# A change to a kernel

A Trainium2 kernel in Tile. Each change is traced through the code before it is run; then its result is given, and at the end why.

## The inputs

From the reference program:

~~~python
D_MODEL = 1024
BATCH = 1
SEQ = 256
DEPTH = 2
HEAD_DIM = 64
N_HEADS_MIX = 4
W_MIX = N_HEADS_MIX * HEAD_DIM
N_MIXERS = 4
QBLK = 128
ROPE_THETA = 500000.0
ROPE_DIMS = HEAD_DIM // 4
EPS = 1e-6
NEG = -1e30
BIG = 1e30
NSA_CMP_LEN = 32
NSA_CMP_STRIDE = 16
NSA_CMP_HIDDEN = 2 * HEAD_DIM
NSA_SEL_LEN = 64
NSA_TOPN = 16
NSA_WINDOW = 512
DIL_CONFIGS = ((128, 1), (512, 4), (2048, 16))
FOX_BIAS_INIT = 2.0
D_FF = 2816
N_EXPERTS = 8
TOP_K = 2
N_DENSE_LAYERS = (DEPTH + 1) // 2
N_MOE_LAYERS = DEPTH // 2
IN_SIZES = (W_MIX, 6 * HEAD_DIM, 3 * N_HEADS_MIX, 3 * W_MIX, 3 * W_MIX, 3 * W_MIX, N_HEADS_MIX, N_MIXERS * D_MODEL)
IN_COLS = sum(IN_SIZES)
POS_OFFSET_MAX = 4096
kernel_name = 'hybrid_nsa_dilated_stickbreak_fox_moe'
~~~

The reference program's inputs, by name, type and shape:

~~~text
x: float32 [1, 256, 1024]
c: float32 [1, 1024]
positions: int32 [1, 256]
w_ada: float32 [2, 1024, 6144]
b_ada: float32 [2, 6144]
norm_mix: float32 [2, 1024]
norm_ffn: float32 [2, 1024]
w_in: float32 [2, 1024, 7056]
qk_gain: float32 [2, 8, 64]
nsa_pe_k: float32 [2, 32, 64]
nsa_pe_v: float32 [2, 32, 64]
nsa_ck_w1: float32 [2, 2048, 128]
nsa_ck_w2: float32 [2, 128, 64]
nsa_cv_w1: float32 [2, 2048, 128]
nsa_cv_w2: float32 [2, 128, 64]
fox_bias: float32 [2, 4]
w_branch: float32 [2, 4, 256, 1024]
w_out: float32 [2, 1024, 1024]
ffn_w1: float32 [1, 1024, 2816]
ffn_w3: float32 [1, 1024, 2816]
ffn_w2: float32 [1, 2816, 1024]
router_w: float32 [1, 1024, 8]
moe_w1: float32 [1, 8, 1024, 2816]
moe_w3: float32 [1, 8, 1024, 2816]
moe_w2: float32 [1, 8, 2816, 1024]
~~~

## The kernel

This version passes the check below. Parts that the changes do not touch are left out, as marked.

~~~python
import math
from collections import deque
from contextlib import ExitStack
import numpy as np
import concourse.bass as bass
import concourse.tile as tile
from concourse import mybir
from concourse._compat import with_exitstack
F32 = mybir.dt.float32
F32R = mybir.dt.float32r
I32 = mybir.dt.int32
U32 = mybir.dt.uint32
# ... lines 13 to 33 left out
for _n, _w in (("aq", 256), ("akv", 384), ("ag", 12), ("b", 768), ("c", 768), ("d", 768), ("df", 4), ("mg", 4096)):
    _IN_OFF[_n] = _o
    _o += _w
def _cols():
# ... lines 38 to 48 left out
    mg = []
    for m in ORDER:
        mg += r(o["mg"] + m * D, D)
    return np.array(feat + tok + mg)
# ... lines 53 to 96 left out
class Stream:
    def __init__(self, nc, plan):
# ... lines 99 to 102 left out
        self.index = {}
        self.pieces = []
        self.first = {}
        for ci, (key, ap, split) in enumerate(plan):
            assert key not in self.index, key
            self.index[key] = ci
# ... lines 109 to 112 left out
        self.done = {}
# ... lines 114 to 120 left out
    def add_slots(self, pool, names, last=None):
        for n in names:
            self.limit[n] = len(self.plan) if last is None else self.index[last]
# ... lines 124 to 149 left out
    def ensure(self, upto):
        nc = self.nc
        while self.nsplit < min(upto, len(self.pieces)):
# ... lines 153 to 163 left out
            self.done[self.nsplit] = (wh[:, :hn], wl[:, :hn])
# ... lines 165 to 167 left out
    def presplit(self, key, n=2):
        self.ensure(self.first[self.index[key]] + n)
    def halves(self, key):
        p = self.first[self.index[key]]
        self.need(self.index[key])
        for h in range(2):
            self.ensure(p + h + 1 + self.look)
            yield self.done.pop(p + h)
    def both(self, key):
        p = self.first[self.index[key]]
        self.need(self.index[key])
        self.ensure(p + 1 + self.look)
        return self.done.pop(p), self.done.pop(p + 1)
    def raw(self, key):
        t, n, _ = self.loaded[self.index[key]]
        return t[:, :n]
    def raw_done(self, key):
        self._release(self.index[key])
# ... lines 186 to 191 left out
    def add(self, gen, first=False):
        self.threads.insert(0 if first else len(self.threads), [gen, 0.0, None])
# ... lines 194 to 250 left out
class Ring:
    def __init__(self, n):
        self.n, self.head, self.tail = n, 0, 0
        self.back = set()
    def take(self, k, ticket):
        if self.head + k - self.tail > self.n:
            return False
        ticket[0] = range(self.head, self.head + k)
        self.head += k
        return True
    def give(self, ticket):
        self.back.update(ticket[0])
        while self.tail in self.back:
            self.back.remove(self.tail)
            self.tail += 1
@with_exitstack
def trunk(ctx, tc, A):
    nc = tc.nc
    pe, dv, sc, gp, sy = nc.tensor, nc.vector, nc.scalar, nc.gpsimd, nc.sync
    ctx.enter_context(tc.manual_schedule())
    cpool = ctx.enter_context(tc.tile_pool(name="cpool", bufs=1))
    rpool = ctx.enter_context(tc.tile_pool(name="rpool", bufs=1))
    wpool = ctx.enter_context(tc.tile_pool(name="wpool", bufs=1))
    sm = ctx.enter_context(tc.tile_pool(name="sm", bufs=2))
    psx = ctx.enter_context(tc.tile_pool(name="psx", bufs=3, space=PSUM))
    psm = ctx.enter_context(tc.tile_pool(name="psm", bufs=2, space=PSUM))
    pst = ctx.enter_context(tc.tile_pool(name="pst", bufs=2, space=PSUM))
    psa = ctx.enter_context(tc.tile_pool(name="psa", bufs=1, space=PSUM))
    def bank(pool, name, tag):
        return pool.tile([P, 512], F32, name=name, tag=tag)
    px = lambda name: bank(psx, name, "x")
    pm = lambda name: bank(psm, name, "m")
    pt = lambda name: bank(pst, name, "t")
    pa = lambda name: bank(psa, name, "a")
    def acc_banks(name):
        return [px(f"{name}{b}") for b in range(3)] + [pa(f"{name}3")]
    plan = []
    def ko(w):
        return w.rearrange("(k p) n -> p k n", p=P)
    def add(key, ap, split=True):
        plan.append((key, ap, split))
    def add_item(it):
        k, l = it[0], it[1]
        if k == "ada":
            add(it, ko(A["w_ada"][l, it[3] * 256:(it[3] + 1) * 256, it[2] * D:(it[2] + 1) * D]), False)
        elif k == "in":
            add(it, A["w_in_tail"][l] if it[2] == 11 else A["w_in"][l, it[2]])
        elif k == "mg":
            add(it, A["w_in"][l, 11 + it[2]])
        elif k == "br":
            add(it, ko(A["w_branch"][l, ORDER[it[2]]]))
        elif k == "cw":
            add(it, A["nsa_ck_w1" if it[2] == 0 else "nsa_cv_w1"][l].rearrange("(j p) n -> p j n", p=P), False)
        elif k == "wo":
            add(it, ko(A["w_out"][l, it[2] * 256:(it[2] + 1) * 256]))
        elif k in ("w1", "w3"):
            add(it, A["ffn_" + k][0, it[2]])
        elif k == "w2":
            add(it, ko(A["ffn_w2"][0, it[2] * 256:(it[2] + 1) * 256]))
        elif k in ("e1", "e3"):
            add(it, A["moe_w1" if k == "e1" else "moe_w3"][0, l, it[2]])
        elif k == "e2":
            add(it, ko(A["moe_w2"][0, l, it[2] * 256:(it[2] + 1) * 256]))
    def seg(l, s):
        return [("ada", l, s, j) for j in range(4)]
    def with_lag(up, down):
        out = []
        for i, u in enumerate(up):
            out += list(u)
            if i:
                out.append(down[i - 1])
        return out + [down[-1]]
    mixf = {}
    for l in range(L):
        mg = [("mg", l, j) for j in range(16)]
        br = [("br", l, j) for j in range(4)]
        f = mg[0:6] + [br[0]] + mg[6:10] + [br[1]] + mg[10:14] + [br[2]] + mg[14:16] + [br[3]]
        if l == 0:
            for i, e in enumerate(seg(0, 2) + seg(0, 4) + seg(0, 3) + seg(0, 5)):
                f.insert(1 + 2 * i, e)
        mixf[l] = f
    ffn_items = with_lag([(("w1", 0, j), ("w3", 0, j)) for j in range(NF)], [("w2", 0, j) for j in range(NF)])
    pairs = [(e, j) for e in range(NE) for j in range(NF)]
    moe_items = with_lag([(("e1", e, j), ("e3", e, j)) for e, j in pairs], [("e2", e, j) for e, j in pairs])
    order = seg(0, 1) + seg(0, 0)
    spread = []
    for s_ in (1, 0, 2, 4, 3, 5):
# ... lines 338 to 345 stand in the diff
                order.append(it)
                if i and spread:
                    order.append(spread.pop(0))
        else:
            order += moe_items
    for it in order:
        add_item(it)
    st = Stream(nc, plan)
    NSLOT, NWH = 4, 3
    st.wtags = [(wpool, str(i)) for i in range(NWH)]
    st.look = NWH - 1
    cst = cpool.tile([P, NCST], F32, name="cst")
    cT = cpool.tile([P, KD], F32, name="cT")
    xT = cpool.tile([P, KD, S], F32, name="xT")
    bada = cpool.tile([P, L, 48], F32, name="bada")
    nrm = cpool.tile([P, 2, L, KD], F32, name="nrm")
    posi = cpool.tile([P, 2], I32, name="posi")
    pe_t = cpool.tile([P, L, 2, 16], F32, name="pe_t")
    cw2 = cpool.tile([P, L, 2, DH], F32, name="cw2")
    foxb = cpool.tile([P, L, NH], F32, name="foxb")
    sy.dma_start(cT, A["c"])
    st.add_slots(rpool, ["r0", "r1"])
    sy.dma_start(xT, A["x"])
    sy.dma_start(cst, A["cst"])
    st.add_slots(rpool, [f"r{i}" for i in range(2, NSLOT)])
    sc.dma_start(bada, A["b_ada"])
    sc.dma_start(nrm[:, 0], A["norm_mix"])
    sc.dma_start(nrm[:, 1], A["norm_ffn"])
    sc.dma_start(posi, A["positions"])
    def C(n, a=0, b=None):
        o, w = CST[n]
        return cst[:, o + a:o + (w if b is None else b)]
    ident = C("ident")
    idr = cpool.tile([P, P], F32R, name="idr")
    def rsqrt(y, t, a):
        dv.tensor_scalar(t.bitcast(I32), a.bitcast(I32), 1, None, op0=OP.logical_shift_right)
        dv.tensor_scalar(y.bitcast(I32), t.bitcast(I32), -1.0, float(0x5F3759DF), op0=OP.mult, op1=OP.add)
        for _ in range(3):
            dv.scalar_tensor_tensor(t, y, -0.5, y, op0=OP.mult, op1=OP.mult)
            dv.tensor_tensor(t, t, a, op=OP.mult)
            dv.scalar_tensor_tensor(y, t, 1.5, y, op0=OP.add, op1=OP.mult)
    def mm3(out, ah, al, bh, bl, start, stop):
        pe.matmul(out, ah, bh, start=start, stop=False)
        pe.matmul(out, ah, bl, start=False, stop=False)
        pe.matmul(out, al, bh, start=False, stop=stop)
    cact = cpool.tile([P, KD], F32, name="cact")
    sc.activation(cact, cT, AF.Tanh, scale=0.5)
    dv.scalar_tensor_tensor(cact, cact, 1.0, cT, op0=OP.add, op1=OP.mult)
    dv.tensor_scalar(cact, cact, 0.5, None, op0=OP.mult)
    for l in range(L):
        sc.dma_start(pe_t[:, l, 0], A["nsa_pe_k"][l])
        sc.dma_start(pe_t[:, l, 1], A["nsa_pe_v"][l])
        sc.dma_start(cw2[:, l, 0], A["nsa_ck_w2"][l])
        sc.dma_start(cw2[:, l, 1], A["nsa_cv_w2"][l])
        sc.dma_start(foxb[:, l], A["fox_bias"][l].partition_broadcast(P))
    mod = {}
    ada_ps = {}
    def ada_step(key):
        _, l, s, j = key
        w = st.raw(key).rearrange("p (k n) -> p k n", k=2)
        if j == 0:
            if "open" not in ada_ps:
                ada_ps["open"] = pa(f"ada{l}{s}")
                ada_ps["n"] = 0
            ada_ps[(l, s)] = (ada_ps["open"], ada_ps["n"])
            ada_ps["n"] += 1
        ps, half = ada_ps[(l, s)]
        for k in range(2):
            kk = 2 * j + k
            for g in range(4):
                pe.matmul(ps[32 * g:32 * (g + 1), half * 256:(half + 1) * 256],
                          cact[:, kk:kk + 1].to_broadcast([P, 32]), w[:, k, g * 256:(g + 1) * 256],
                          start=(kk == 0), stop=(kk == KD - 1), tile_position=(0, 32 * g))
        st.raw_done(key)
    def ada_fin(l, s):
        ps, half = ada_ps.pop((l, s))
        if "open" in ada_ps:
            ada_ps.pop("open")
# ... lines 424 to 433 left out
    def ada_thread(l, segs):
        for s in segs:
            ac = sm.tile([P, D], F32, name=f"adacc{l}{s}", tag="adacc", bufs=1)
            for j in range(4):
                key = ("ada", l, s, j)
                yield lambda: st.arrive.get(st.index[key], 1e9) <= wv.pe + 1.0 or wv.stuck
# ... lines 440 to 494 left out
        def feed(self, d):
            sq = sm.tile([P, S], F32, name=f"sq{self.tag}{d}", tag="sq")
            sc.activation(sq, xT[:, d, :], AF.Square)
            if d == 0:
                self.ps = pt(f"nps{self.tag}")
            self._sum(sq, d == 0, d == KD - 1)
        def finish(self, l, which):
            a = sm.tile([P, 2], F32, name="na", tag="na")
            y = sm.tile([P, 2], F32, name="ny", tag="ny")
            t = sm.tile([P, 2], F32, name="nt", tag="nt")
            dv.tensor_scalar(a, self.ps[:, 0:2], 1.0 / D, EPS, op0=OP.mult, op1=OP.add)
            rsqrt(y, t, a)
            rb = pt(f"nrb{self.tag}")
            for i in range(2):
                pe.matmul(rb[:, i * P:(i + 1) * P], y[:, i:i + 1].to_broadcast([P, P]), ident, start=True, stop=True)
            s = 0 if which == 0 else 3
            g1 = sm.tile([P, KD], F32, name="g1", tag="g1")
            dv.scalar_tensor_tensor(g1, mod[(l, s + 1)], 1.0, nrm[:, which, l], op0=OP.add, op1=OP.mult)
            sh = mod[(l, s)]
            def first(d):
                u = sm.tile([P, S], F32, name=f"u{self.tag}{d}", tag="nu", bufs=3)
                dv.scalar_tensor_tensor(u, xT[:, d, :], g1[:, d:d + 1], rb[:, :S], op0=OP.mult, op1=OP.mult)
                sc.activation(hh[:, d, :], u, AF.Identity, bias=sh[:, d:d + 1])
                return u
            us = [first(0)]
            for d in range(KD):
                if d + 1 < KD:
                    us.append(first(d + 1))
                dv.scalar_tensor_tensor(hl[:, d, :], us[d], sh[:, d:d + 1], hh[:, d, :].bitcast(F32),
                                        op0=OP.add, op1=OP.subtract)
    wv = Weave()
    def need(ci):
        wv.until(lambda: ci < st.nload)
        wv.pe = max(wv.pe, st.arrive[ci] - 2.6 * st.look)
    st.need = need
    st.clock = lambda: max(wv.pe, wv.dv)
    HALF = 2.62
    SPLIT_D, SPLIT_A = 1.14, 0.95
    cd = lambda n: 0.13 + 1.04e-3 * n
    ca = lambda n: 0.2 + 0.83e-3 * n
    def feat_chunk(key, ps, evac=(0, 0)):
        for h, (wh, wl) in enumerate(st.halves(key)):
            whv = wh.rearrange("p (k n) -> p k n", k=4)
            wlv = wl.rearrange("p (k n) -> p k n", k=4)
            for t in range(2):
                for k in range(4):
                    kk = h * 4 + k
                    mm3(ps[:, t * S:(t + 1) * S], whv[:, k, t * P:(t + 1) * P], wlv[:, k, t * P:(t + 1) * P],
                        hh[:, kk, :], hl[:, kk, :], start=(kk == 0 and t == 0), stop=(kk == KD - 1 and t == 1))
            if h == 0:
                wv.main(HALF, SPLIT_D, SPLIT_A)
    def tok_chunk(key, ps, n):
        for h, (wh, wl) in enumerate(st.halves(key)):
            whv = wh.rearrange("p (k n) -> p k n", k=4)
            wlv = wl.rearrange("p (k n) -> p k n", k=4)
            for i in range(2):
                for k in range(4):
                    kk = h * 4 + k
                    mm3(ps[:, i * 256:i * 256 + n], hh[:, kk, i * P:(i + 1) * P], hl[:, kk, i * P:(i + 1) * P],
                        whv[:, k, :], wlv[:, k, :], start=(kk == 0 and i == 0), stop=(kk == KD - 1 and i == 1))
            if h == 0:
                wv.main(HALF, SPLIT_D, SPLIT_A)
    def acc_chunk(key, ps4, xh, xl, first, last):
        for h, (wh, wl) in enumerate(st.halves(key)):
            for d in range(KD):
                mm3(ps4[d // 2][:, (d % 2) * S:(d % 2 + 1) * S], wh[:, d * P:(d + 1) * P], wl[:, d * P:(d + 1) * P],
                    xh[h], xl[h], start=(first and h == 0 and d % 2 == 0), stop=(last and h == 1 and d % 2 == 1))
            wv.main(HALF, SPLIT_D, SPLIT_A)
    def mixer(l, mb, mp):
        qk = mp.tile([P, 2, NQK], F32, name="qk")
        vt = mp.tile([P, 2, NV], F32, name="vt")
        gain = mp.tile([P, 8, DH], F32, name="gain")
        sc.dma_start(gain, A["qk_gain"][l].partition_broadcast(P))
        cqT = mp.tile([P, 2, S], F32, name="cqT", tag="qT0")
        ckT = mp.tile([P, 2, 2, S], F32, name="ckT", tag="kT0")
        ss = mp.tile([P, 2, 23], F32, name="ss")
        merged = mb.tile([P, KD, S], F32, name="merged")
        gate = mp.tile([P, 2, 12], F32, name="gate")
        g3 = gate.rearrange("p i (h g) -> p i h g", g=3)
        G, oT, TP, cm = {}, {}, {}, {}
        done = set()
        has = lambda *ks: (lambda: all(k in done for k in ks))
        rx, rP, rT, rO = Ring(3), Ring(2), Ring(2), Ring(2)
        rq0, rq1 = Ring(1), Ring(1)
        def evac_tok(ps, c0, n):
            v = ps.rearrange("p (i n) -> p i n", i=2)
            a, b = c0, c0 + n
            if a < NQK:
                e = min(b, NQK)
                dv.tensor_copy(qk[:, :, a:e], v[:, :, 0:e - a])
                sq = mp.tile([P, 2, 256], F32, name="qsq", tag="t2k", bufs=2)
                sc.activation(sq[:, :, 0:e - a], v[:, :, 0:e - a], AF.Square)
                dv.reduce_sum(ss[:, :, a // DH:e // DH],
                              sq[:, :, 0:e - a].rearrange("p i (h d) -> p i h d", d=DH), axis=AX.X)
            if b > NQK:
                s0 = max(a, NQK)
                sc.activation(vt[:, :, s0 - NQK:b - NQK], v[:, :, s0 - a:b - a], AF.Copy)
        def norm_heads(h0, h1, rows):
            n = h1 - h0
            a = mp.tile([P, 2, 8], F32, name="ha", tag="ha", bufs=2)
            y = mp.tile([P, 2, 8], F32, name="hy", tag="hy", bufs=2)
            t = mp.tile([P, 2, 8], F32, name="ht", tag="ht", bufs=2)
            av, yv, tv = a[:, :, 0:n], y[:, :, 0:n], t[:, :, 0:n]
            dv.tensor_scalar(av, ss[:, :, h0:h1], 1.0 / DH, EPS, op0=OP.mult, op1=OP.add)
            rsqrt(yv, tv, av)
            yield (2.4, 0, 0)
            q = qk[:, :, h0 * DH:h1 * DH].rearrange("p i (h d) -> p i h d", d=DH)
            dv.tensor_tensor(q, q, yv[:, :, :, None].to_broadcast([P, 2, n, DH]), op=OP.mult)
            yield (cd(n * 128), 0, 0)
            for (r0, r1, gi) in rows:
                q = qk[:, :, r0 * DH:r1 * DH].rearrange("p i (h d) -> p i h d", d=DH)
                dv.tensor_tensor(q, q, gain[:, gi:gi + 1, :][:, None].to_broadcast([P, 2, r1 - r0, DH]), op=OP.mult)
                yield (cd((r1 - r0) * 128), 0, 0)
        def rope(h0, h1):
            n = h1 - h0
            v = qk[:, :, h0 * DH:h1 * DH].rearrange("p i (h d) -> p i h d", d=DH)
            x1, x2 = v[:, :, :, 0:8], v[:, :, :, 8:16]
            ts = [mp.tile([P, 2, 8, 8], F32, name=f"rp{j}", tag=f"rp{j}", bufs=1) for j in range(4)]
            t = [x[:, :, 0:n, :] for x in ts]
            cb = cos[:, :, None, :].to_broadcast([P, 2, n, 8])
            sb = sin[:, :, None, :].to_broadcast([P, 2, n, 8])
            dv.tensor_tensor(t[0], x1, cb, op=OP.mult)
            dv.tensor_tensor(t[1], x2, sb, op=OP.mult)
            dv.tensor_tensor(t[2], x2, cb, op=OP.mult)
            yield (3 * cd(16 * n), 0, 0)
            dv.tensor_tensor(t[3], x1, sb, op=OP.mult)
            dv.tensor_tensor(x1, t[0], t[1], op=OP.subtract)
            dv.tensor_tensor(x2, t[2], t[3], op=OP.add)
            yield (3 * cd(16 * n) + 0.3, 0, 0)
        def transp(name, srcs, tag):
            n = len(srcs)
            ps = pt("ps" + name)
            for j, f in enumerate(srcs):
                for i in range(2):
                    pe.transpose(ps[:, j * S + i * P:j * S + (i + 1) * P], f(i), ident)
            t = mp.tile([P, n, S], F32, name=name, tag=tag)
            sc.activation(t, ps[:, :n * S], AF.Copy)
            TP[name] = t
            return (0, ca(n * S), n * 0.43)
        def key_blocks(t, ps):
            gp.memset(t, 0.0)
            for j in range(2):
                r = slice(j * DH, (j + 1) * DH)
                sc.activation(t[r, :, j, :], ps[r, :].rearrange("p (a k) -> p a k", a=2), AF.Copy)
        def transp_k(name, srcs, tag):
            ps = pt("ps" + name)
            for j, f in enumerate(srcs):
                for i in range(2):
                    pe.transpose(ps[:, j * S + i * P:j * S + (i + 1) * P], f(i), ident)
            t = mp.tile([P, 2, 2, S], F32, name=name, tag=tag)
            key_blocks(t, ps)
            TP[name] = t
            return (0, 2 * ca(512), 0.86)
        def pair(c0):
            return lambda i: qk[:, i, c0:c0 + P]
        def dup(src, c0):
            def f(i):
                t = mp.tile([P, 2, DH], F32, name=f"dup{c0}_{i}", tag="dup", bufs=4)
                gp.tensor_copy(t, src[:, i, c0:c0 + DH][:, None, :].to_broadcast([P, 2, DH]))
                return t.rearrange("p a d -> p (a d)")
            return f
        def scores(name, q, k, kshared=None):
            tk = [None]
            yield lambda: rx.take(3, tk)
            s0 = px(name + "s0")
# ... lines 660 to 669 left out
        def softmax(name, m0, m1, gate=None, out=None):
            s0, s1, tk = cm.pop("S" + name)
            if out is None:
                kp = [None]
                yield lambda: rP.take(1, kp)
# ... lines 675 to 691 left out
            for a in range(2):
# ... lines 693 to 695 left out
                if a == 1:
                    rx.give(tk)
# ... lines 698 to 702 left out
            if gate is not None:
                s2 = su.rearrange("p (i h) -> p i h", i=2)
                dv.tensor_tensor(s2, s2, gate, op=OP.mult)
# ... lines 706 to 712 left out
        def stick(name):
            s0, s1, tk = cm.pop("S" + name)
            ku, kp = [None], [None]
            yield lambda: rP.take(1, ku)
            yield lambda: rP.take(1, kp)
            U = mp.tile([P, 1552], F32, name="U" + name, tag="Pm", bufs=2)
            Pm = mp.tile([P, 1552], F32, name="P" + name, tag="Pm", bufs=2)
            t0 = Pm[:, 0:512].rearrange("p (h k) -> p h k", h=NH)
            t1 = Pm[:, 512:1536].rearrange("p (h k) -> p h k", h=NH)
            u0 = U[:, 0:516].rearrange("p (h k) -> p h k", h=NH)
            u1 = U[:, 516:1544].rearrange("p (h k) -> p h k", h=NH)
            gp.memset(u0[:, :, P:P + 1], 1.0)
            gp.memset(u1[:, :, S:S + 1], 1.0)
            sc.activation(t0, s0.rearrange("p (h k) -> p h k", h=NH), AF.Tanh, scale=0.0625)
            yield (0, ca(512), 0)
            for a in range(2):
                sc.activation(t1[:, 2 * a:2 * a + 2, :], s1[a].rearrange("p (h k) -> p h k", h=2), AF.Tanh, scale=0.0625)
                yield (0, ca(512), 0)
            rx.give(tk)
            Mb = C("M")[:, None, :].to_broadcast([P, NH, P])
            zb = C("zero", 0, 1)
            for t, u, w in ((t0, u0, P), (t1, u1, S)):
                dv.tensor_scalar(u[:, :, 0:w], t, -0.5, 0.5, op0=OP.mult, op1=OP.add)
                dv.tensor_tensor(u[:, :, w - P:w], u[:, :, w - P:w], Mb, op=OP.max)
                yield (cd(512) + cd(4 * w) * 0.6, 0, 0)
                for h in range(NH):
                    dv.tensor_tensor_scan(u[:, h, 0:w][:, ::-1], u[:, h, 0:w][:, ::-1], zb.to_broadcast([P, w]), 1.0,
                                          op0=OP.mult, op1=OP.add)
                    if h % 2:
                        yield (2 * cd(w), 0, 0)
                for a in range(2):
                    hs = slice(2 * a, 2 * a + 2)
                    dv.tensor_tensor(t[:, hs], u[:, hs, 1:w + 1], u[:, hs, 0:w], op=OP.subtract)
                yield (2 * cd(2 * w), 0, 0)
            rP.give(ku)
            cm["P" + name] = (t0, t1, kp)
        def pT(name):
            p0, p1, kp = cm.pop("P" + name)
            kt = [None]
            yield lambda: rT.take(1, kt)
            yield "sync"
            t = mp.tile([P, 1536], F32, name="T" + name, tag="PT", bufs=2)
            for a in range(2):
                ps = pt(f"t{name}{a}")
                for b in range(2):
                    h = 2 * a + b
                    pe.transpose(ps[:, b * S:b * S + P], p0[:, h, :], ident)
                    pe.transpose(ps[:, b * S + P:b * S + S], p1[:, h, 0:P], ident)
                sc.activation(t[:, a * 512:(a + 1) * 512], ps, AF.Copy)
                yield (0, ca(512), 0.86)
            ps = pt(f"t{name}2")
            for h in range(NH):
                pe.transpose(ps[:, h * P:(h + 1) * P], p1[:, h, P:S], ident)
            sc.activation(t[:, 1024:1536], ps, AF.Copy)
            rP.give(kp)
            yield (0, ca(512), 0.86)
            cm["T" + name] = (t[:, 0:1024].rearrange("p (h q) -> p h q", h=NH),
                              t[:, 1024:1536].rearrange("p (h q) -> p h q", h=NH), kt)
        def pv(mi, name, parts, extra=None):
            ko_ = [None]
            yield lambda: rO.take(1, ko_)
            yield "sync"
            ps = pt("o" + name)
            n_mm = 0
            for p in range(2):
                for i in range(2):
                    for j in range(2):
                        h = 2 * p + j
                        out = ps[j * DH:(j + 1) * DH, p * S + i * P:p * S + (i + 1) * P]
                        ops = []
                        for (t0, t1, _), v in parts:
                            ops.append((v(0, h), t0[:, h, i * P:(i + 1) * P]))
                            if i:
                                ops.append((v(1, h), t1[:, h, :]))
                        if extra is not None:
                            ops.append(extra(h, i))
                        for n, (lh, rh) in enumerate(ops):
                            pe.matmul(out, lh, rh, start=(n == 0), stop=(n == len(ops) - 1), tile_position=(0, j * DH))
                        n_mm += len(ops)
            for (_, _, kt), _ in parts:
                rT.give(kt)
            oh = mb.tile([P, 512], F32R, name="oh" + name, tag="oh", bufs=2)
            ol = mb.tile([P, 512], F32R, name="ol" + name, tag="ol", bufs=2)
            sc.activation(oh, ps, AF.Copy)
            dv.tensor_tensor(ol, ps, oh.bitcast(F32), op=OP.subtract)
            oT[mi] = (oh, ol, ko_)
            yield (cd(512), ca(512), n_mm * 0.11)
        def compress_in():
            dk, dvv = dup(qk, C_KC), dup(vt, V_VC)
            ins = [dk(0), dk(1), dvv(0), dvv(1)]
            yield (1.0, 0, 0)
            yield "sync"
            ps = pt("cin")
            for i in range(4):
                pe.transpose(ps[:, i * P:(i + 1) * P], ins[i], ident)
            for kv in range(2):
                blk = mp.tile([P, 16, 32], F32, name=f"blk{kv}")
                gp.memset(blk, 0.0)
                v = ps[:, kv * S:(kv + 1) * S].rearrange("p (c j r) -> p c j r", c=16, j=8)
                for par in range(2):
                    r = slice(par * DH, (par + 1) * DH)
                    for jh in range(2):
                        dv.tensor_tensor(blk[r, jh * 8:jh * 8 + 8, 0:15],
                                         v[r, jh:jh + 15, :, par].rearrange("p c j -> p j c"),
                                         pe_t[r, l, kv, jh * 8:jh * 8 + 8][:, :, None].to_broadcast([DH, 8, 15]),
                                         op=OP.add)
                cm[("blk", kv)] = blk
            yield (8 * 0.3, 0, 0.86)
        def compress_hidden(kv):
            w = st.raw(("cw", l, kv)).rearrange("p (j n) -> p j n", j=16)
            blk = cm[("blk", kv)]
            ps = pt(f"ch{kv}")
            for r in range(4):
                for g in range(4):
                    j = 4 * r + g
                    pe.matmul(ps[32 * g:32 * (g + 1), 0:P], blk[:, j, :], w[:, j, :], start=(r == 0), stop=(r == 3),
                              tile_position=(0, 32 * g))
            st.raw_done(("cw", l, kv))
            t = mp.tile([P, P], F32, name=f"chs{kv}", tag="chs", bufs=2)
            dv.tensor_copy(t, ps[:, 0:P])
            cm[("hid", kv)] = t
            return (cd(128), 0, 0.9)
        def compress_out():
            ps = pt("ch2")
            for kv in range(2):
                pe.matmul(ps[:, kv * 32:(kv + 1) * 32], cm[("hid", kv)], C("sel"), start=True, stop=True)
            x = mp.tile([P, 64], F32, name="gx", tag="gx", bufs=1)
            y = mp.tile([P, 64], F32, name="gy", tag="gy", bufs=1)
            dv.tensor_copy(x, ps[:, 0:64])
            dv.tensor_tensor(y, x, x, op=OP.mult)
            dv.tensor_scalar(y, y, 0.044715, 1.0, op0=OP.mult, op1=OP.add)
            dv.tensor_tensor(y, y, x, op=OP.mult)
            yield (1.0, 0, 0.45)
            sc.activation(y, y, AF.Tanh, scale=math.sqrt(2 / math.pi))
            yield (0, 0.3, 0)
            dv.scalar_tensor_tensor(y, y, 1.0, x, op0=OP.add, op1=OP.mult)
            gb = mp.tile([P, 6, 32], F32, name="gb")
            dv.tensor_scalar(gb[:, 0, :], y[:, 0:32], 0.5, None, op0=OP.mult)
            dv.tensor_scalar(gb[:, 2:6, :], y[:, 32:64][:, None, :].to_broadcast([P, 4, 32]), 0.5, None, op0=OP.mult)
            w2d = mp.tile([P, 2, DH], F32, name="w2d")
            gp.tensor_copy(w2d, cw2[:, l, 0][:, None, :].to_broadcast([P, 2, DH]))
            yield (0.8, 0, 0)
            yield "sync"
            ps = pt("ckv")
            pe.matmul(ps[:, 0:32], w2d.rearrange("p a d -> p (a d)"), gb[:, 0, :], start=True, stop=True)
            pe.matmul(ps[:, 64:128], gb[:, 2:6, :].rearrange("p a c -> p (a c)"), cw2[:, l, 1], start=True, stop=True)
            kc = mp.tile([P, 2, 32], F32, name="ckc")
            vc = mp.tile([P, NH, DH], F32, name="cvc")
            gp.memset(kc, 0.0)
            gp.memset(vc, 0.0)
            for j in range(2):
                sc.activation(kc[j * DH:(j + 1) * DH, j, :], ps[j * DH:(j + 1) * DH, 0:32], AF.Copy)
            for h in range(NH):
                sc.activation(vc[32 * h:32 * (h + 1), h, :], ps[32 * h:32 * (h + 1), 64:128], AF.Copy)
            cm["kc"], cm["vc"] = kc, vc
            yield (0, 6 * 0.25, 0.45)
        def cmp_attn():
            kc, q = cm["kc"], TP["anr"]
            tk = [None]
            yield lambda: rx.take(1, tk)
            yield "sync"
            ps = px("cs")
            for i in range(2):
                for p in range(2):
                    o = (i * 4 + 2 * p) * 32
                    pe.matmul(ps[:, o:o + 64], q[:, p, i * P:(i + 1) * P], kc, start=True, stop=True)
            pc = mp.tile([P, 2, NH, 32], F32, name="pc")
            for i in range(2):
                dv.scalar_tensor_tensor(pc[:, i], ps[:, i * P:(i + 1) * P].rearrange("p (h k) -> p h k", h=NH), 0.125,
                                        C("cmask", i * 32, i * 32 + 32)[:, None, :].to_broadcast([P, NH, 32]),
                                        op0=OP.mult, op1=OP.add)
            rx.give(tk)
            mx = mp.tile([P, 8], F32, name="cmx", tag="cmx", bufs=2)
            su = mp.tile([P, 8], F32, name="csu", tag="csu", bufs=2)
            f = pc.rearrange("p i h k -> p (i h) k")
            dv.tensor_reduce(mx, f, axis=AX.X, op=OP.max)
            dv.tensor_tensor(f, f, mx[:, :, None].to_broadcast([P, 8, 32]), op=OP.subtract)
# ... lines 890 to 909 left out
        def fox():
# ... lines 911 to 916 left out
            sc.activation(y, y, AF.Exp, scale=-1.0)
            sc.activation(y, y, AF.Ln, bias=1.0)
            yield (0, 3.2, 0)
            dv.tensor_scalar(x, x, 0.0, None, op0=OP.min)
            dv.tensor_tensor(lf, y, x, op=OP.subtract)
            yield (0.4, 0, 0)
            kp = [None]
            yield lambda: rP.take(1, kp)
            yield "sync"
            FBt = mp.tile([P, 1552], F32, name="FB", tag="Pm", bufs=2)
            FB = FBt[:, 0:1536].rearrange("p (h k) -> p h k", h=NH)
            for a in range(2):
                ps = pt(f"fb{a}")
                for b in range(2):
                    h = 2 * a + b
                    o = b * S
                    pe.matmul(ps[:, o:o + P], lf[:, 0, h:h + 1].to_broadcast([P, P]), C("U"), start=True, stop=True)
                    pe.matmul(ps[:, o + P:o + S], lf[:, 0, h:h + 1].to_broadcast([P, P]), C("ones"), start=True,
                              stop=False)
                    pe.matmul(ps[:, o + P:o + S], lf[:, 1, h:h + 1].to_broadcast([P, P]), C("U"), start=False, stop=True)
                v = ps.rearrange("p (b k) -> p b k", b=2)
                Cb = C("C")[:, None, :].to_broadcast([P, 2, P])
                f = FB[:, 2 * a:2 * a + 2, :]
                dv.tensor_tensor(f[:, :, 0:P], v[:, :, 0:P], Cb, op=OP.add)
                sc.activation(f[:, :, P:S], v[:, :, 0:P], AF.Copy)
                dv.tensor_tensor(f[:, :, S:384], v[:, :, P:S], Cb, op=OP.add)
                yield (2 * cd(256), ca(256), 1.3)
            cm["FB"] = (FB, kp)
        def caus0():
            return C("C")[:, None, :].to_broadcast([P, NH, P])
        def caus1(a):
            o = CST["zero"][0]
            return cst[:, o:o + S][:, None, :].to_broadcast([P, 2, S])
        def vv(c0, shared=False):
            return lambda kt, h: vt[:, kt, c0 + (0 if shared else h * DH):c0 + (0 if shared else h * DH) + DH]
        def unit_c():
            yield has("ck")
            yield "sync"
            yield from scores("c", cqT, ckT)
            rq0.give(cm["rq0c"])
            yield from stick("c")
            yield from pT("c")
            yield has("in10")
            yield from pv(0, "c", [(cm["Tc"], vv(V_C))])
        def unit_b():
            yield has("in3")
            yield from norm_heads(0, 8, [(0, 4, 4), (4, 8, 5)])
            yield from rope(0, 8)
            tk = [None]
            yield lambda: rq1.take(1, tk)
            yield "sync"
            yield transp("bq", [pair(C_BQ), pair(C_BQ + P)], "qT1")
            yield transp_k("bk", [pair(C_BK), pair(C_BK + P)], "kT1")
            yield "sync"
            yield from scores("b", TP["bq"], TP["bk"])
            rq1.give(tk)
            yield from softmax("b", C("ln0")[:, None, :].to_broadcast([P, NH, P]),
                               lambda a: C("ln1")[:, None, :].to_broadcast([P, 2, S]))
            yield from pT("b")
            yield has("in9")
            yield from pv(1, "b", [(cm["Tb"], vv(V_B))])
        def unit_d():
            yield has("in7")
            yield from norm_heads(15, 23, [(15, 19, 6), (19, 23, 7)])
            tk = [None]
            yield lambda: rq0.take(1, tk)
            yield "sync"
            yield transp("dq", [pair(C_DQ), pair(C_DQ + P)], "qT0")
            yield transp_k("dk", [pair(C_DK), pair(C_DK + P)], "kT0")
            yield has("in11")
            yield from fox()
            yield "sync"
            yield from scores("d", TP["dq"], TP["dk"])
            rq0.give(tk)
            FB, kp = cm["FB"]
            yield from softmax("d", FB[:, :, 0:P], lambda a: FB[:, 2 * a:2 * a + 2, P:384], out=(FB, kp))
            yield from pT("d")
            yield from pv(2, "d", [(cm["Td"], vv(V_D))])
# ... lines 995 to 1000 stand in the diff
            dks, dkw = dup(qk, C_KS), dup(qk, C_KW)
            tk = [None]
            yield lambda: rq1.take(1, tk)
            ks = [dks(0), dks(1), dkw(0), dkw(1)]
            yield (1.0, 0, 0)
            yield "sync"
            yield transp("ar", [pair(C_AQ), pair(C_AQ + P)], "qT1")
            yield transp_k("kk", [lambda i: ks[i], lambda i: ks[2 + i]], "kT1")
            yield has("in11")
            sc.activation(gate, vt[:, :, V_AG:V_AG + 12], AF.Tanh, scale=0.5)
            dv.tensor_scalar(gate, gate, 0.5, 0.5, op0=OP.mult, op1=OP.add)
            yield (0.3, 0.3, 0)
            done.add("gate")
            yield "sync"
            yield from scores("s", TP["ar"], TP["kk"], 0)
            yield from softmax("s", caus0(), caus1, g3[:, :, :, 1])
            yield "sync"
            yield from scores("w", TP["ar"], TP["kk"], 1)
            rq1.give(tk)
            yield from pT("s")
            yield from softmax("w", caus0(), caus1, g3[:, :, :, 2])
            yield from pT("w")
# ... lines 1023 to 1030 stand in the diff
            yield compress_hidden(0)
# ... lines 1032 to 1044 stand in the diff
        ps = pm("pcq")
        feat_chunk(("in", l, 0), ps)
        sc.activation(cqT, ps, AF.Copy)
        wv.main(HALF, SPLIT_D, SPLIT_A + ca(512))
        ps = pm("pck")
        feat_chunk(("in", l, 1), ps)
        key_blocks(ckT, ps)
        done.add("ck")
        wv.main(HALF, SPLIT_D, SPLIT_A + 2 * ca(512))
        for j in range(10):
            c0 = j * 256
            n = min(256, NTOK - c0)
            ps = pm(f"pt{j}")
            tok_chunk(("in", l, 2 + j), ps, n)
            evac_tok(ps, c0, n)
            done.add(f"in{2 + j}")
            wv.main(HALF, SPLIT_D + (2 * cd(512) if c0 < NQK else 0), SPLIT_A + ca(512))
        for it in mixf[l]:
            if it[0] == "ada":
                wv.pump()
            elif it[0] == "mg":
                ps = pm(f"mg{it[2]}")
                feat_chunk(it, ps)
                g = mp.tile([P, 512], F32, name=f"G{it[2]}", tag="G", bufs=6)
                sc.activation(g, ps, AF.Tanh, scale=0.5)
                G[it[2]] = g
                wv.main(HALF, SPLIT_D, SPLIT_A + ca(512))
            else:
                mi = it[2]
                wv.until(lambda: mi in oT)
                oh, ol, kt = oT.pop(mi)
                w01 = st.both(it)
                for b in range(4):
                    ps = pm(f"br{mi}{b}")
                    for t in range(2):
                        d = 2 * b + t
                        for h in range(2):
                            mm3(ps[:, t * S:(t + 1) * S], w01[h][0][:, d * P:(d + 1) * P],
                                w01[h][1][:, d * P:(d + 1) * P], oh[:, h * S:(h + 1) * S], ol[:, h * S:(h + 1) * S],
                                start=(t == 0 and h == 0), stop=(t == 1 and h == 1))
                    g = G.pop(mi * 4 + b)
                    mv = merged[:, 2 * b:2 * b + 2, :].rearrange("p a t -> p (a t)")
                    if mi == 0:
                        dv.scalar_tensor_tensor(mv, g, 1.0, ps, op0=OP.add, op1=OP.mult)
                    else:
                        t2 = mp.tile([P, 512], F32, name="brt", tag="t2k", bufs=2)
                        dv.scalar_tensor_tensor(t2, g, 1.0, ps, op0=OP.add, op1=OP.mult)
                        gp.tensor_tensor(mv, mv, t2, op=OP.add)
                    if b == 3:
                        rO.give(kt)
                    wv.main(1.31, SPLIT_D / 2 + cd(512) + 0.4, SPLIT_A / 2)
        return merged
    def out_proj(l, mb, merged, norm_next):
        banks = acc_banks(f"wo{l}")
        for j in range(4):
            mh = mb.tile([P, 512], F32R, name=f"mh{j}", tag="oh", bufs=2)
            ml = mb.tile([P, 512], F32R, name=f"ml{j}", tag="ol", bufs=2)
            mv = merged[:, 2 * j:2 * j + 2, :].rearrange("p a t -> p (a t)")
            sc.activation(mh, mv, AF.Copy, scale=0.5)
            dv.scalar_tensor_tensor(ml, mv, 0.5, mh.bitcast(F32), op0=OP.mult, op1=OP.subtract)
            acc_chunk(("wo", l, j), banks, [mh[:, 0:S], mh[:, S:512]], [ml[:, 0:S], ml[:, S:512]], j == 0, j == 3)
        residual(banks, mod[(l, 2)], norm_next)
    def residual(banks, g, norm_next):
        for d in range(KD):
            dv.scalar_tensor_tensor(xT[:, d, :], banks[d // 2][:, (d % 2) * S:(d % 2 + 1) * S], g[:, d:d + 1],
                                    xT[:, d, :], op0=OP.mult, op1=OP.add)
            norm_next.feed(d)
    def ffn(fp, norm_next):
        banks = acc_banks("f2")
        acts = {}
        wv.dv = wv.ac = wv.pe
        wv.add(ada_thread(1, (1, 0, 2, 4, 3, 5)), True)
        st.add_slots(fp, [f"f{i}" for i in range(8)], ("w2", 0, NF - 1))
        def up(j):
            pA = pm(f"fa{j}")
            feat_chunk(("w1", 0, j), pA)
            s = fp.tile([P, 512], F32, name=f"fs{j}", tag="fs", bufs=2)
            sc.activation(s, pA, AF.Silu)
            wv.main(HALF, SPLIT_D, SPLIT_A + ca(512))
# ... lines 1124 to 1143 left out
    def moe(fp):
# ... lines 1145 to 1273 left out
        def flip_act(e, j):
            a = acts.pop((e, j))
            p2 = pt(f"at{e}_{j}")
# ... lines 1277 to 1385 left out
    for l in range(L):
        nf = Norm(f"f{l}")
        first = ("w1", 0, 0) if l == 0 else ("e1", 0, 0)
        with ExitStack() as bc:
            mb = bc.enter_context(tc.tile_pool(name=f"mixb{l}", bufs=1))
            with ExitStack() as mc:
                mp = mc.enter_context(tc.tile_pool(name=f"mix{l}", bufs=1))
# ... lines 1393 to 1460 left out
~~~

## The check

Each version is built for the chip and then run in the instruction-level simulator with its race detector on. The run must end, and the outputs must be finite and agree with the reference within bounds. A version can fail by a data race, a semaphore race, a deadlock, NaN or inf, wrong values, a read of memory that it has not written, or a refusal by the build. The simulator fills memory that was never written with NaN and refuses most reads of bytes that still belong to an earlier tile. Tile gives a tile its slot at its first write; tiles of one tag take their slots in the order in which the code first writes them, while other ready work may be reordered; a deadlock over slots is found when the kernel is built.

## Change 1, to the kernel above

~~~diff
--- before.py
+++ after.py
@@ -338,8 +338,7 @@
         spread += seg(1, s_)
     for l in range(L):
         f = list(mixf[l])
-        at = f.index(("mg", l, 5))
-        f[at:at] = [("cw", l, 0), ("cw", l, 1)]
+        f[1:1] = [("cw", l, 0), ("cw", l, 1)]
         order += [("in", l, j) for j in range(12)] + f + [("wo", l, j) for j in range(4)]
         if l == 0:
             for i, it in enumerate(ffn_items):
@@ -995,6 +994,7 @@
         def unit_a():
             yield has("in5")
             yield from norm_heads(8, 15, [(8, 12, 0), (12, 13, 2), (13, 14, 3), (14, 15, 1)])
+            done.add("kc")
             yield "sync"
             yield transp("anr", [pair(C_AQ), pair(C_AQ + P)], "anr")
             yield from rope(8, 14)
@@ -1023,8 +1023,7 @@
             yield lambda: "pcT" in cm
             yield from pv(3, "a", [(cm["Ts"], vv(V_VS, True)), (cm["Tw"], vv(V_VW, True))], cmp_extra)
         def unit_cmp():
-            yield has("in7", "gate")
-            yield lambda: "anr" in TP
+            yield has("in7", "kc")
             yield from compress_in()
             yield lambda: st.arrive.get(st.index[("cw", l, 1)], 1e9) <= wv.pe or wv.stuck
             yield "sync"
@@ -1032,13 +1031,15 @@
             yield compress_hidden(1)
             yield "sync"
             yield from compress_out()
+            yield lambda: "anr" in TP
+            yield has("gate")
             yield "sync"
             yield from cmp_attn()
         tk0 = [None]
         rq0.take(1, tk0)
         cm["rq0c"] = tk0
         wv.dv = wv.ac = wv.pe
-        for u in (unit_c, unit_b, unit_d, unit_a, unit_cmp):
+        for u in (unit_cmp, unit_c, unit_b, unit_d, unit_a):
             wv.add(u())
         if l == 0:
             wv.add(ada_thread(0, (2, 4, 3, 5)), True)
~~~

### Trace

1. Hunks in order.
   - Plan: `f[1:1]` puts both `cw` items straight after `("mg", l, 0)` instead of before `("mg", l, 5)`. This touches the ring `r0..r3`.
   - `unit_a`: `done.add("kc")` is set after `norm_heads(8, 15, ...)`.
   - `unit_cmp`: the entry wait goes from in7 + gate + anr to in7 + kc. It touches tags `dup`, `blk*` and `t`.
   - `unit_cmp`: the waits for anr and gate move to just before `cmp_attn`.
   - `unit_cmp` becomes the first of the five threads.

2. Plan positions. For l=0, `mixf[0]` begins mg0, ada, mg1, ada. The new order is mg0, cw0, cw1, ada, mg1. The old one had mg4, ada, cw0, cw1, mg5. Both put three unsplit items between two split ones in four slots. The mixer iterates `mixf[l]`, which holds no cw, so its loop is unchanged. Each key still enters the plan once.

3. Can cw hold slots while main waits for mg1 or mg2? The slots return through `st.raw_done(("cw", l, kv))`, which now needs in7, kc and `compress_in`. kc needs in5 and DVE work only, with no ring ticket. Main has finished in11 before mg0, so no needed event lies behind mg1. `need` uses `wv.until`, which lets the threads run. The old gate chain was longer: it went through `rq1` and unit_b's scores.

4. Could `wv.stuck` let `st.raw(("cw", l, 0))` run before the load? The unit can now sit at that wait from in7 on. The Stream and Weave bodies are left out. The in-chunks release slots through their own splits, and no printed line shows a stall there. Nothing is concluded from the unseen lines.

5. Is head 14 final at kc? `rows` ends with (14, 15, 1), and the flag follows the whole generator. `rope(8, 14)` stops before head 14, so `dup(qk, C_KC)` gets the same unrotated value as before. This read closes.

6. Is V_VC written by in7? The old gate implied in11, so this matters. NQK is 23*64 = 1472. in7 is j=5, columns 1280 to 1536, so `evac_tok` fills vt 0..64 by then. in9 reaches 576, in10 832, in11 976. `_cols` and the V_ constants are left out. The waits fit three 64-wide parts first, then B 192..448 (in9), C 448..704 (in10) and D 704..960 (in11). The unit's own `has("in7", ...)` has a purpose only if vc is the first part, because kc is already covered by in5. The printed evidence favours 0..64 but does not prove it.

7. Tag `dup`, bufs=4. `compress_in` writes four tiles and so does unit_a (`dks`, `dkw`). Formerly gate ordered cmp after the `kk` transposes. Could they now cross? A cycle arises if one unit's copies come first and the other's transposes come first on PE. After kc, unit_a still has a sync, anr, rope and `rq1.take`, held by unit_b until its scores are written. cmp needs only one yield and one sync, and it stands first of the five units. If kc follows in7, cmp's copies and transposes come first. The bad order is unit_a's copies before in7 with cmp overtaking. That needs unit_b's norm, rope, transposes and scores (which also need unit_c's `rx`), and unit_a's rope, all within the few chunks before in7. It looks unlikely, but no printed line excludes it.

8. PSUM tag `t`: `cin`, `ch*`, `ch2` and `ckv` are each allocated, filled and evacuated between yields, so no tile is held open across another unit. `chs` has two slots for two tiles. `gx` and `gy` serve one unit.

9. `cmp_attn`: gate and `TP["anr"]` are awaited immediately before it. It takes one `rx` ticket and scores take all three, so psx first writes keep ticket order. cmp gives its ticket back without needing another, and no cycle forms.

10. `rP` for unit_c: `stick` takes two tickets. unit_b's softmax comes after `rx` is given, when c holds both. c, b, d and a keep their mutual order.

11. Operands: `compress_in`, `compress_hidden` and `compress_out` are unedited, so engines and memories stay as they were. GpSimd reads only SBUF (`qk`, `vt`, `cw2`), consistent with the Trainium skill's PSUM page, which denies it PSUM. Tile orders vt's ScalarE writes before the GpSimd reads issued later.

12. Weighing. The riskiest new access is the early `dup(vt, V_VC)`, closed by in7 if vc occupies vt 0..64. Next is the shared `dup` tag, where a crossing would be a build-time deadlock. Neither is shown to fail, and every other moved wait is restored before its use. The forecast is a pass, with deadlock the main alternative.

Verdict before the run: it passes the check (chance of passing: 71 in 100).

### Result

The version deadlocked.

~~~text
DeadlockException: Deadlock detected!
Tile dup896_0_2368 (needed by I-2369, InstTensorCopy from kernel.py::652) is waiting for a slot of tag 'dup' of pool 'mix0' (bufs=4); all of that tag's slots are held by dup768_0_2279, dup768_1_2281, dup832_0_2283, dup832_1_2285.
Tile raw53_2462 (needed by I-2463, InstDMACopy from kernel.py::141) is waiting for a slot of tag 'r3' of pool 'rpool' (bufs=1); all of that tag's slots are held by raw52_2435.
If the tiles on a line above must be live at the same time, raise bufs= for their tag or give some of them another tag.
  line 1457, in kernel: with tile.TileContext(nc) as tc:
~~~

## Trying a fix

Step 7 found this crossing. `unit_a` holds all four `dup` slots (dup768_*, dup832_*) before its `kk` transposes, when `compress_in` first writes dup896_0. The `r3` line is likely a consequence. A repair can keep each unit's copies and transposes together; a ticket does so without more SBUF.

~~~diff
--- before.py
+++ after.py
@@ -575,5 +575,5 @@
         has = lambda *ks: (lambda: all(k in done for k in ks))
         rx, rP, rT, rO = Ring(3), Ring(2), Ring(2), Ring(2)
-        rq0, rq1 = Ring(1), Ring(1)
+        rq0, rq1, rD = Ring(1), Ring(1), Ring(1)
         def evac_tok(ps, c0, n):
             v = ps.rearrange("p (i n) -> p i n", i=2)
@@ -799,4 +799,6 @@
         def compress_in():
             dk, dvv = dup(qk, C_KC), dup(vt, V_VC)
+            kd = [None]
+            yield lambda: rD.take(1, kd)
             ins = [dk(0), dk(1), dvv(0), dvv(1)]
             yield (1.0, 0, 0)
@@ -805,4 +807,5 @@
             for i in range(4):
                 pe.transpose(ps[:, i * P:(i + 1) * P], ins[i], ident)
+            rD.give(kd)
             for kv in range(2):
                 blk = mp.tile([P, 16, 32], F32, name=f"blk{kv}")
@@ -1002,4 +1005,6 @@
             tk = [None]
             yield lambda: rq1.take(1, tk)
+            kd = [None]
+            yield lambda: rD.take(1, kd)
             ks = [dks(0), dks(1), dkw(0), dkw(1)]
             yield (1.0, 0, 0)
@@ -1007,4 +1012,5 @@
             yield transp("ar", [pair(C_AQ), pair(C_AQ + P)], "qT1")
             yield transp_k("kk", [lambda i: ks[i], lambda i: ks[2 + i]], "kT1")
+            rD.give(kd)
             yield has("in11")
             sc.activation(gate, vt[:, :, V_AG:V_AG + 12], AF.Tanh, scale=0.5)
~~~

The one-place ring `rD` lets only one unit write its four `dup` tiles until its transposes stand in the program, so each slot's release precedes the next first write. `unit_a` takes it after `rq1`, and neither unit waits for another ticket while holding it, so no ring cycle forms. No space is added. The remaining risk is a second fault around the `cw` slots or `V_VC` in left-out lines. Chance of passing: 85 in 100.

The patched version passed the check.

The run confirms that making the two groups of `dup` copies exclusive removes the deadlock; the patched version was not run on a chip. That no second fault lay behind the `r3` line fits its reading as a consequence, but does not trace it. The patch cures the fault, adds no tile and keeps every part of the change. It gives up interleaving the two groups, and `unit_a` returns its ticket only when resumed after the `kk` yield.

## Why change 1 failed

The deciding rule, from the message and the code, is that a tile's first write must not wait for slots whose freeing reads can themselves run only after that write. Likely the `cin` transposes were also written ahead of the `kk` transposes on the in-order PE queue; the message does not name that pair.

Before the change, `has("in7", "gate")` kept the groups apart, since `done.add("gate")` follows the `kk` transposes.

On a chip. The build stops while the instructions are being ordered, so no program exists and nothing reaches a chip.

The trace in hindsight. Step 7 described the crossing, as "unit_a's copies before in7 with cmp overtaking", and then set it aside as one that "looks unlikely", while admitting that "no printed line excludes it". It assumed that thread position and chunk timing keep the two groups apart. Neither is a wait. Its sentence "If kc follows in7, cmp's copies and transposes come first" is unsupported for the same reason. Tying the bad order to in7 was unsupported too: if `raw53` is plan item 53, its load, written fewer than 100 numbers after `dup896_0_2368`, shows that main was by then far past in7, which is plan item 15.

The printed code showed the gap. `rq1` is never taken by `unit_cmp`, `kc` is added before `unit_a`'s copies, and three yields stand between those copies and the `kk` transposes. The removed `"gate"` was the only entry wait of `unit_cmp` that is set after those transposes.

Step 12's "every other moved wait is restored before its use" holds for the data uses only: the gate wait returns before `cmp_attn`, but its second job, ordering `compress_in` after `kk`, is not restored. Step 3 listed what the `cw` release needs and left out the `dup` slots.

To carry over. When a change moves a unit's entry wait earlier, list every tag it shares with other units and find the line that keeps its first writes from falling between another unit's writes and the reads that free the slots. If only expected timing separates them and the groups together need more than `bufs` slots, treat a deadlock as possible until the order of the freeing reads rules it out.
